# Matmul order in the PSUM residual sum inside mix_out's norms_last

A Trainium2 kernel in Tile, reviewed for correctness before it was run.

## The reference

~~~python
import math
import jax, jax.numpy as jnp
from jax import lax
import numpy as np
D_MODEL = 1024
BATCH = 1
SEQ = 256
DEPTH = 2
GRID_W = 64
CTX_LEN = 256
N_BRANCH = 4
BRANCH_W = 512
GDN_HEADS = 4
GDN_DK = 128
GDN_DV = 128
GDN_CHUNK = 64
SHORT_CONV = 5
CONF_KW = 31
CONF_GROUPS = 4
FFT_GROUPS = 4
SGU_CHUNK = 128
SGU_GROUPS = 4
MOE_GROUPS = 4
MOE_PER_GROUP = 4
N_EXPERTS = MOE_GROUPS * MOE_PER_GROUP
MOE_TOPK = 2
EXPERT_HIDDEN = 512
DN_ALPHA = (2 * DEPTH) ** 0.25
DN_BETA = (8 * DEPTH) ** -0.25
LN_EPS = 1e-6
OFF_Q = 0
OFF_K = OFF_Q + GDN_HEADS * GDN_DK
OFF_V = OFF_K + GDN_HEADS * GDN_DK
OFF_Z = OFF_V + GDN_HEADS * GDN_DV
OFF_A = OFF_Z + GDN_HEADS * GDN_DV
OFF_B = OFF_A + 2 * GDN_HEADS
OFF_CONF = OFF_B + 2 * GDN_HEADS
OFF_FFT = OFF_CONF + 2 * BRANCH_W
OFF_SGU = OFF_FFT + BRANCH_W
OFF_GATE = OFF_SGU + 2 * BRANCH_W
N_IN = OFF_GATE + N_BRANCH * D_MODEL
kernel_name = 'hybrid_gdn_conformer_fnet_sgu_hmoe'
def layer_norm(x, eps=LN_EPS):
    xf = x.astype(jnp.float32)
    mu = jnp.mean(xf, -1, keepdims=True)
    var = jnp.mean(jnp.square(xf - mu), -1, keepdims=True)
    return ((xf - mu) * lax.rsqrt(var + eps)).astype(x.dtype)
def affine_ln(x, g, b):
    return layer_norm(x) * g + b
def group_ln(x, g, b, groups):
    shp = x.shape
    y = layer_norm(x.reshape(*shp[:-1], groups, shp[-1] // groups)).reshape(shp)
    return y * g + b
def rms_norm(x, w, eps=LN_EPS):
    xf = x.astype(jnp.float32)
    return xf * lax.rsqrt(jnp.mean(jnp.square(xf), -1, keepdims=True) + eps) * w
def l2_normalize(x, eps=LN_EPS):
    xf = x.astype(jnp.float32)
    return xf * lax.rsqrt(jnp.sum(jnp.square(xf), -1, keepdims=True) + eps)
def modulate(x, shift, scale):
    return layer_norm(x) * (1 + scale) + shift
def depthwise_conv(x, w):
    k, ch = w.shape
    return lax.conv_general_dilated(x, w[:, None, :].astype(x.dtype), window_strides=(1,),
                                    padding=[(k // 2, k // 2)],
                                    dimension_numbers=('NWC', 'WIO', 'NWC'),
                                    feature_group_count=ch)
def sincos_2d(n, d):
    rows = n // GRID_W
    row = jnp.broadcast_to(jnp.arange(rows, dtype=jnp.float32)[:, None], (rows, GRID_W)).reshape(-1)
    col = jnp.broadcast_to(jnp.arange(GRID_W, dtype=jnp.float32)[None, :], (rows, GRID_W)).reshape(-1)
    quarter = d // 4
    omega = 1.0 / (10000.0 ** (jnp.arange(quarter, dtype=jnp.float32) / quarter))
    def enc(pos):
        ang = pos[:, None] * omega[None, :]
        return jnp.concatenate([jnp.sin(ang), jnp.cos(ang)], -1)
    return jnp.concatenate([enc(row), enc(col)], -1)
def gdn_chunk_scan(q, k, v, g, beta, s0):
    bsz, t, h, dk = q.shape
    dv = v.shape[-1]
    cs = GDN_CHUNK
    n = t // cs
    def to_chunks(a):
        a = a.reshape(bsz, n, cs, h, *a.shape[3:])
        return jnp.moveaxis(a, 3, 1)
    q, k, v, g, beta = (to_chunks(a) for a in (q, k, v, g, beta))
    gc = jnp.cumsum(g, axis=-1)
    incl = jnp.tril(jnp.ones((cs, cs), bool))
    strict = jnp.tril(jnp.ones((cs, cs), bool), -1)
    decay = jnp.exp(jnp.where(incl, gc[..., :, None] - gc[..., None, :], -jnp.inf))
    kb = k * beta[..., None]
    kk = jnp.einsum('bhnid,bhnjd->bhnij', kb, k) * decay
    a_mat = jnp.eye(cs, dtype=jnp.float32) + jnp.where(strict, kk, 0.0)
    rhs = jnp.concatenate([v * beta[..., None], kb * jnp.exp(gc)[..., None]], -1)
    sol = lax.linalg.triangular_solve(a_mat, rhs, left_side=True, lower=True, unit_diagonal=True)
    u, w = sol[..., :dv], sol[..., dv:]
    attn = jnp.einsum('bhnid,bhnjd->bhnij', q, k) * decay
    qg = q * jnp.exp(gc)[..., None]
    g_last = gc[..., -1]
    kd = k * jnp.exp(g_last[..., None] - gc)[..., None]
    def step(s, xs):
        w_n, u_n, qg_n, kd_n, attn_n, gl_n = xs
        v_new = u_n - jnp.einsum('bhcd,bhde->bhce', w_n, s)
        o_n = jnp.einsum('bhcd,bhde->bhce', qg_n, s) + jnp.einsum('bhij,bhje->bhie', attn_n, v_new)
        s = s * jnp.exp(gl_n)[..., None, None] + jnp.einsum('bhcd,bhce->bhde', kd_n, v_new)
        return s, o_n
    xs = tuple(jnp.moveaxis(a, 2, 0) for a in (w, u, qg, kd, attn, g_last))
    s_fin, o = lax.scan(step, s0, xs)
    o = o.transpose(1, 0, 3, 2, 4).reshape(bsz, t, h, dv)
    return o, s_fin
def gdn_inputs(p, conv_w, a_log, dt_bias):
    bsz, t, _ = p.shape
    qkv = jax.nn.silu(depthwise_conv(p[..., OFF_Q:OFF_Z], conv_w)).astype(jnp.float32)
    q = l2_normalize(qkv[..., OFF_Q:OFF_K].reshape(bsz, t, GDN_HEADS, GDN_DK)) * (GDN_DK ** -0.5)
    k = l2_normalize(qkv[..., OFF_K:OFF_V].reshape(bsz, t, GDN_HEADS, GDN_DK))
    v = qkv[..., OFF_V:OFF_Z].reshape(bsz, t, GDN_HEADS, GDN_DV)
    a = p[..., OFF_A:OFF_B].astype(jnp.float32).reshape(bsz, t, 2, GDN_HEADS)
    b = p[..., OFF_B:OFF_CONF].astype(jnp.float32).reshape(bsz, t, 2, GDN_HEADS)
    g = -jnp.exp(a_log.astype(jnp.float32)) * jax.nn.softplus(a + dt_bias.astype(jnp.float32))
    beta = jax.nn.sigmoid(b)
    return q, k, v, g, beta
def gdn_bidirectional(inputs, s0_f, s0_b):
    q, k, v, g, beta = inputs
    o_f, s_f = gdn_chunk_scan(q, k, v, g[:, :, 0], beta[:, :, 0], s0_f)
    flip = lambda a: jnp.flip(a, axis=1)
    o_b, s_b = gdn_chunk_scan(flip(q), flip(k), flip(v), flip(g[:, :, 1]), flip(beta[:, :, 1]), s0_b)
    return o_f + flip(o_b), s_f, s_b
def gdn_branch(o, p, norm_w):
    bsz, t = p.shape[:2]
    z = p[..., OFF_Z:OFF_A].astype(jnp.float32).reshape(bsz, t, GDN_HEADS, GDN_DV)
    y = rms_norm(o, norm_w.astype(jnp.float32)) * jax.nn.silu(z)
    return y.reshape(bsz, t, GDN_HEADS * GDN_DV).astype(p.dtype)
def conformer_branch(p, dw_w, dw_b, ln_g, ln_b):
    a, gt = jnp.split(p[..., OFF_CONF:OFF_FFT], 2, axis=-1)
    h = depthwise_conv(a * jax.nn.sigmoid(gt), dw_w) + dw_b
    return jax.nn.silu(group_ln(h, ln_g, ln_b, CONF_GROUPS))
def fourier_branch(p):
    bsz, t = p.shape[:2]
    h = p[..., OFF_FFT:OFF_SGU].astype(jnp.float32).reshape(bsz, t, FFT_GROUPS, BRANCH_W // FFT_GROUPS)
    y = jnp.fft.fft2(h, axes=(1, 3), norm='ortho').real
    return y.reshape(bsz, t, BRANCH_W).astype(p.dtype)
def sgu_branch(p, ln_g, ln_b, ws, bs):
    bsz, t = p.shape[:2]
    u, v = jnp.split(jax.nn.gelu(p[..., OFF_SGU:OFF_GATE]), 2, axis=-1)
    v = group_ln(v, ln_g, ln_b, SGU_GROUPS)
    vc = v.reshape(bsz, t // SGU_CHUNK, SGU_CHUNK, SGU_GROUPS, BRANCH_W // SGU_GROUPS)
    s = jnp.einsum('gpq,bnqgc->bnpgc', ws, vc) + bs.T[None, None, :, :, None]
    return u * s.reshape(bsz, t, BRANCH_W)
def token_mix_out(p, o_gdn, gdn_norm_w, conf_dw_w, conf_dw_b, conf_ln_g, conf_ln_b,
                  sgu_ln_g, sgu_ln_b, sgu_ws, sgu_bs, w_branch, w_out, b_out):
    bsz, t = p.shape[:2]
    branches = jnp.stack([gdn_branch(o_gdn, p, gdn_norm_w),
                          conformer_branch(p, conf_dw_w, conf_dw_b, conf_ln_g, conf_ln_b),
                          fourier_branch(p),
                          sgu_branch(p, sgu_ln_g, sgu_ln_b, sgu_ws, sgu_bs)], axis=2)
    proj = jnp.einsum('btiw,iwd->btid', branches, w_branch)
    gates = jax.nn.sigmoid(p[..., OFF_GATE:].reshape(bsz, t, N_BRANCH, D_MODEL))
    merged = jnp.sum(gates * proj, axis=2)
    return merged @ w_out + b_out
def hier_moe(h, rg_w, rg_b, re_w, re_b, w_gate, w_up, w_down):
    shp = h.shape
    tok = h.reshape(-1, shp[-1])
    glog = (tok @ rg_w + rg_b).astype(jnp.float32)
    gprob = jax.nn.softmax(glog, axis=-1)
    gsel = jnp.argmax(glog, axis=-1)
    gp = jnp.max(gprob, axis=-1, keepdims=True)
    elog = (tok @ re_w + re_b).astype(jnp.float32).reshape(-1, MOE_GROUPS, MOE_PER_GROUP)
    elog_sel = jnp.sum(elog * jax.nn.one_hot(gsel, MOE_GROUPS, dtype=jnp.float32)[:, :, None], axis=1)
    top_v, top_i = lax.top_k(elog_sel, MOE_TOPK)
    top_w = jax.nn.softmax(top_v, axis=-1) * gp
    eidx = gsel[:, None] * MOE_PER_GROUP + top_i
    comb = jnp.sum(jax.nn.one_hot(eidx, N_EXPERTS, dtype=jnp.float32) * top_w[..., None], axis=1)
    out = jnp.zeros(tok.shape, jnp.float32)
    for e in range(N_EXPERTS):
        hid = jax.nn.silu(tok @ w_gate[e]) * (tok @ w_up[e])
        out = out + comb[:, e:e + 1] * (hid @ w_down[e])
    return out.reshape(shp).astype(h.dtype)
def setup_inputs(seed: int = 0) -> dict:
    key = jax.random.key(seed)
    keys = jax.random.split(key, 48)
    counter = [0]
    def nk():
        k = keys[counter[0]]
        counter[0] += 1
        return k
    def nrm(shape, scale):
        return jax.random.normal(nk(), shape, jnp.float32) * scale
    L, D = DEPTH, D_MODEL
    x = nrm((BATCH, SEQ, D), 1.0)
    c = nrm((BATCH, D), 1.0)
    ctx = nrm((BATCH, CTX_LEN, D), 1.0)
    c_ctx = nrm((D,), 1.0)
    w_mod = nrm((L, D, 6 * D), 0.5 * D ** -0.5)
    b_mod = nrm((L, 6 * D), 0.02)
    w_in = nrm((L, D, N_IN), D ** -0.5)
    b_in = nrm((L, N_IN), 0.02)
    gdn_conv_w = nrm((L, SHORT_CONV, OFF_Z), SHORT_CONV ** -0.5)
    gdn_a_log = jnp.log(jax.random.uniform(nk(), (L, 2, GDN_HEADS), jnp.float32, 1.0, 16.0))
    dt = jnp.exp(jax.random.uniform(nk(), (L, 2, GDN_HEADS), jnp.float32, math.log(1e-3), math.log(1e-1)))
    gdn_dt_bias = dt + jnp.log(-jnp.expm1(-dt))
    gdn_norm_w = 1.0 + nrm((L, GDN_DV), 0.02)
    conf_dw_w = nrm((L, CONF_KW, BRANCH_W), CONF_KW ** -0.5)
    conf_dw_b = nrm((L, BRANCH_W), 0.02)
    conf_ln_g = 1.0 + nrm((L, BRANCH_W), 0.02)
    conf_ln_b = nrm((L, BRANCH_W), 0.02)
    sgu_ln_g = 1.0 + nrm((L, BRANCH_W), 0.02)
    sgu_ln_b = nrm((L, BRANCH_W), 0.02)
    sgu_ws = nrm((L, SGU_GROUPS, SGU_CHUNK, SGU_CHUNK), 0.5 * SGU_CHUNK ** -0.5)
    sgu_bs = 1.0 + nrm((L, SGU_GROUPS, SGU_CHUNK), 0.02)
    w_branch = nrm((L, N_BRANCH, BRANCH_W, D), DN_BETA * BRANCH_W ** -0.5)
    w_out = nrm((L, D, D), DN_BETA * D ** -0.5)
    b_out = nrm((L, D), 0.02)
    ln1_g = 1.0 + nrm((L, D), 0.02)
    ln1_b = nrm((L, D), 0.02)
    ln2_g = 1.0 + nrm((L, D), 0.02)
    ln2_b = nrm((L, D), 0.02)
    router_group_w = nrm((L, D, MOE_GROUPS), D ** -0.5)
    router_group_b = nrm((L, MOE_GROUPS), 0.01)
    router_expert_w = nrm((L, D, N_EXPERTS), D ** -0.5)
    router_expert_b = nrm((L, N_EXPERTS), 0.01)
    expert_w_gate = nrm((L, N_EXPERTS, D, EXPERT_HIDDEN), D ** -0.5)
    expert_w_up = nrm((L, N_EXPERTS, D, EXPERT_HIDDEN), D ** -0.5)
    expert_w_down = nrm((L, N_EXPERTS, EXPERT_HIDDEN, D), DN_BETA * EXPERT_HIDDEN ** -0.5)
    return {'x': x, 'c': c, 'ctx': ctx, 'c_ctx': c_ctx, 'w_mod': w_mod, 'b_mod': b_mod,
            'w_in': w_in, 'b_in': b_in, 'gdn_conv_w': gdn_conv_w, 'gdn_a_log': gdn_a_log,
            'gdn_dt_bias': gdn_dt_bias, 'gdn_norm_w': gdn_norm_w, 'conf_dw_w': conf_dw_w,
            'conf_dw_b': conf_dw_b, 'conf_ln_g': conf_ln_g, 'conf_ln_b': conf_ln_b,
            'sgu_ln_g': sgu_ln_g, 'sgu_ln_b': sgu_ln_b, 'sgu_ws': sgu_ws, 'sgu_bs': sgu_bs,
            'w_branch': w_branch, 'w_out': w_out, 'b_out': b_out, 'ln1_g': ln1_g, 'ln1_b': ln1_b,
            'ln2_g': ln2_g, 'ln2_b': ln2_b, 'router_group_w': router_group_w,
            'router_group_b': router_group_b, 'router_expert_w': router_expert_w,
            'router_expert_b': router_expert_b, 'expert_w_gate': expert_w_gate,
            'expert_w_up': expert_w_up, 'expert_w_down': expert_w_down}
def reference(x, c, ctx, c_ctx, w_mod, b_mod, w_in, b_in, gdn_conv_w, gdn_a_log, gdn_dt_bias, gdn_norm_w,
              conf_dw_w, conf_dw_b, conf_ln_g, conf_ln_b, sgu_ln_g, sgu_ln_b, sgu_ws, sgu_bs,
              w_branch, w_out, b_out, ln1_g, ln1_b, ln2_g, ln2_b, router_group_w, router_group_b,
              router_expert_w, router_expert_b, expert_w_gate, expert_w_up, expert_w_down):
    bsz, n_lat, d = x.shape
    h_lat = x + sincos_2d(n_lat, d).astype(x.dtype)[None]
    h_ctx = ctx
    s_zero = jnp.zeros((bsz, GDN_HEADS, GDN_DK, GDN_DV), jnp.float32)
    for l in range(DEPTH):
        last = l == DEPTH - 1
        mod_lat = jnp.split((jax.nn.silu(c) @ w_mod[l] + b_mod[l])[:, None, :], 6, axis=-1)
        mod_ctx = jnp.split((jax.nn.silu(c_ctx) @ w_mod[l] + b_mod[l])[None, None, :], 6, axis=-1)
        mix_w = (gdn_norm_w[l], conf_dw_w[l], conf_dw_b[l], conf_ln_g[l], conf_ln_b[l],
                 sgu_ln_g[l], sgu_ln_b[l], sgu_ws[l], sgu_bs[l], w_branch[l], w_out[l], b_out[l])
        moe_w = (router_group_w[l], router_group_b[l], router_expert_w[l], router_expert_b[l],
                 expert_w_gate[l], expert_w_up[l], expert_w_down[l])
        p_lat = modulate(h_lat, mod_lat[0], mod_lat[1]) @ w_in[l] + b_in[l]
        p_ctx = modulate(h_ctx, mod_ctx[0], mod_ctx[1]) @ w_in[l] + b_in[l]
        gdn_c = gdn_inputs(p_ctx, gdn_conv_w[l], gdn_a_log[l], gdn_dt_bias[l])
        o_ctx, s_f, s_b = gdn_bidirectional(gdn_c, s_zero, s_zero)
        gdn_l = gdn_inputs(p_lat, gdn_conv_w[l], gdn_a_log[l], gdn_dt_bias[l])
        o_lat, _, _ = gdn_bidirectional(gdn_l, s_f, s_b)
        y_lat = token_mix_out(p_lat, o_lat, *mix_w)
        h_lat = affine_ln(DN_ALPHA * h_lat + mod_lat[2] * y_lat, ln1_g[l], ln1_b[l])
        m_lat = hier_moe(modulate(h_lat, mod_lat[3], mod_lat[4]), *moe_w)
        h_lat = affine_ln(DN_ALPHA * h_lat + mod_lat[5] * m_lat, ln2_g[l], ln2_b[l])
        if not last:
            y_ctx = token_mix_out(p_ctx, o_ctx, *mix_w)
            h_ctx = affine_ln(DN_ALPHA * h_ctx + mod_ctx[2] * y_ctx, ln1_g[l], ln1_b[l])
            m_ctx = hier_moe(modulate(h_ctx, mod_ctx[3], mod_ctx[4]), *moe_w)
            h_ctx = affine_ln(DN_ALPHA * h_ctx + mod_ctx[5] * m_ctx, ln2_g[l], ln2_b[l])
    return h_lat
_drawn_inputs = setup_inputs
def setup_inputs(seed=0):
    import zlib
    import numpy as np
    out = dict(_drawn_inputs(seed))
    spreads = {}
    factors = {'ctx': 8.0,
     'c_ctx': 8.0,
     'b_mod': 6.8,
     'b_in': 8.0,
     'gdn_a_log': 8.0,
     'gdn_dt_bias': 6.122,
     'gdn_norm_w': 64.0,
     'conf_dw_b': 8.0,
     'conf_ln_g': 64.0,
     'conf_ln_b': 64.0,
     'sgu_ln_g': 22.201,
     'sgu_ln_b': 32.16,
     'sgu_ws': 3.967,
     'sgu_bs': 27.291,
     'b_out': 8.0,
     'router_group_b': 25.793,
     'router_expert_b': 37.366}
    for name, (base, spread) in spreads.items():
        noise = np.random.default_rng([zlib.crc32(name.encode()), seed]).standard_normal(out[name].shape)
        drawn = base * np.exp(spread * noise) if base else spread * noise
        out[name] = __import__('jax').numpy.asarray(drawn.astype(out[name].dtype))
    for name, factor in factors.items():
        out[name] = (out[name] * factor).astype(out[name].dtype)
    return out
~~~

## The kernel before

This version passed the check below.

Parts that the change does not touch are left out, as marked.

~~~python
import itertools
import math
from contextlib import ExitStack
import numpy as np
import concourse.bass as bass
import concourse.tile as tile
from concourse import mybir
F32 = mybir.dt.float32
F32R = mybir.dt.float32r
BF16 = mybir.dt.bfloat16
I32 = mybir.dt.int32
AF = mybir.ActivationFunctionType
ALU = mybir.AluOpType
AX = mybir.AxisListType
P = 128
D = 1024
KD = 8
NL = 2
NE = 16
EH = 512
SEQ = 256
EPS = 1e-6
ALPHA = (2 * NL) ** 0.25
PAIRS = ((0, 3), (1, 2))
STEPS = ((0, 0), (1, 0), (1, 1), (0, 1))
O_Q, O_K, O_V, O_Z, O_AB, O_CONF, O_FFT, O_SGU, O_GATE, O_END = (
    0, 512, 1024, 1536, 2048, 2064, 3088, 3600, 4624, 8720)
PART = (("b_cm", 68), ("conv_w", 60), ("norm_w", 1), ("dw_w", 124), ("dw_b", 4), ("cln_g", 4), ("cln_b", 4),
        ("sln_g", 4), ("sln_b", 4), ("b_out", 8))
ROWS = (("dt", 8), ("alog", 8), ("b_ab", 16))
KINDS = ([int(c) for c in "11" "10110101101010"], [int(c) for c in "00" "10101010000000"])
# ... lines 32 to 39 left out
SLOT_RANK = [slot_ranks(k) for k in KINDS]
# ... lines 41 to 46 left out
PO, NP_ = offsets(PART)
RO, NR_ = offsets(ROWS)
CONST = (("mB", 192), ("A", 512), ("A16", 256), ("mB16", 32), ("nodiag", 64), ("I16", 16), ("bd", 4),
         ("half", 2), ("lvl", 128), ("first4", 4), ("key0", 16), ("hoff", 1))
CO, NC_ = offsets(CONST)
CONSTB = (("identb", 128), ("negE", 192), ("posI", 64), ("U", 128), ("meta", 36), ("iota", 128), ("cap", 32))
CB, NCB_ = offsets(CONSTB)
CONSTF = (("cs", 128), ("ct", 256), ("st", 256))
CF, NCF_ = offsets(CONSTF)
# ... lines 56 to 110 left out
def layout(i):
# ... lines 112 to 141 left out
    c = constants()
    f["ident"] = np.eye(P, dtype=np.float32)
    f["const"], f["constb"], f["constf"] = pack(c, CONST), pack(c, CONSTB), pack(c, CONSTF)
    wall = np.concatenate([wi[:, :, :O_AB], wi[:, :, O_CONF:]], 2)
# ... lines 146 to 158 left out
class Build:
    RINGS = dict(w=("w", WB), wh=("wh", 4), wl=("wl", 4),
# ... lines 161 to 163 left out
    RINGS_G = dict(vo=("vo", 6), E1=("e1", 3), G1=("e1", 3), G16=("e1", 3), E16=("e1", 3),
                   **{n: ("d2", D2) for n in ("W", "R", "RT", "t1", "vn", "tmp", "o2", "KQ", "Rx", "Ux", "vns", "XU", "wsT", "sbs", "vln")},
                   attnT=("attnT", 2), ZT=("ZT", 2), ktok=("ktok", 2), S=("S", 1), qk=("qk", 1), cx=("cx", 1), RU=("RU", 1), RTU=("RTU", 1), ktmp=("ktmp", 1), k16=("k16", 1), kn16=("kn16", 1))
    RINGS_X = dict(xh=("xh", 1), xl=("xl", 1), merged=("merged", 1), yT=("merged", 1))
    RINGS_W = dict(w2=("w2", 6), xTh=("xT", 4), xTl=("xT", 4), rowt4=("xT", 4), hid=("hid", 2), hidT=("hidT", 2), rowt2=("hidT", 2), ix=("ix", 1), ixd=("ixd", 1), h=("h", 1),
# ... lines 169 to 177 left out
    def sb(self, shape, tag, dtype=F32):
# ... lines 179 to 186 left out
        return pool.tile(list(shape), dtype, tag=ring, name=self.nm(tag), bufs=bufs)
    def ps(self, tag="mm"):
        return self.psum.tile([P, 512], F32, tag=tag, name=self.nm("ps" + tag), bufs=4)
# ... lines 190 to 204 left out
    def run(self):
        tc = self.tc
        with ExitStack() as ctx:
            self.base = ctx.enter_context(tc.tile_pool(name="sb", bufs=1))
            self.poolX = ctx.enter_context(tc.tile_pool(name="x", bufs=1))
            self.poolG = self.poolW = None
            self.psum = ctx.enter_context(tc.tile_pool(name="ps", bufs=4, space=bass.MemoryType.PSUM))
# ... lines 212 to 216 left out
    def tr(self, out, in_, p=0):
        self.nc.tensor.transpose(out, in_, self.ident[p:p + in_.shape[0], p:p + in_.shape[0]])
    def tt(self, out, a, b, op=ALU.mult, eng=None):
        (eng or self.nc.vector).tensor_tensor(out, a, b, op)
    def act(self, out, in_, func=AF.Copy, **k):
        self.nc.scalar.activation(out, in_, func, **k)
    def setup(self):
# ... lines 224 to 238 left out
        nc.vector.memset(self.onesb, 1.0)
        self.ident = self.sb([P, P], "ident")
        self.const = self.sb([P, NC_], "const")
        self.constb = self.sb([P, NCB_], "constb", BF16)
# ... lines 243 to 247 left out
        for s in (1, 0):
# ... lines 249 to 253 left out
            if s == 1:
                nc.gpsimd.dma_start(self.ident, self.a["ident"])
    def late(self, dst, src):
        self.tc.keep_in_program_order(self.nc.sync.dma_start(dst, src))
    def setup2(self):
# ... lines 259 to 266 left out
        self.idr = self.sb([4, 4], "idr", F32R)
        self.act(self.idr, self.ident[0:4, 0:4])
    def wload(self, src):
        t = self.sb([P, D], "w")
# ... lines 271 to 324 left out
    def mod_group(self, pt, t, g, k):
        m = g % 2
        self.mm(pt[32 * g:32 * g + 32, :], self.silc[:, k, :], t[:, 512 * m:512 * m + 512],
                k == 0, k == KD - 1, tile_position=(0, 32 * g), skip_group_check=True)
    def mod_mm(self, pt, l, b, hf, k, ring):
        t = self.mod_tile(l, b, hf, k, ring)
# ... lines 331 to 493 left out
    def qk_norm(self, grp, raws, nseg):
        nc = self.nc
        nt = 256 * nseg
        T = nt // 128
# ... lines 498 to 533 left out
    def ab(self, l):
# ... lines 535 to 580 left out
        A = self.c("A").rearrange("p (k n) -> p k n", k=4)
# ... lines 582 to 614 left out
    def gdn_base(self):
        nc = self.nc
        U = self.sb([P, 16, 32], "Ux")
# ... lines 618 to 645 left out
        Q = self.sb([P, 512], "Ux")
        nc.vector.transpose(Q, U.rearrange("p c i -> p (c i)"))
        Qv = Q.rearrange("p (c g r) -> p g c r", c=16, g=2)
        R = self.sb([P, 512], "Ux")
# ... lines 650 to 658 left out
        RT = self.sb([P, 512], "Ux")
# ... lines 660 to 665 left out
    def gdn_pair(self, tp, need_o, home=None):
# ... lines 667 to 672 left out
        A = self.c("A").rearrange("p (k i) -> p k i", k=4)
# ... lines 674 to 679 left out
        XU = self.sb([P, 512], "XU")
# ... lines 681 to 683 left out
        for k in range(nk):
            G = self.sb([P, 4, 64], "G1")
# ... lines 686 to 691 left out
            E = self.sb([P, 4, 64], "E1")
# ... lines 693 to 698 left out
        R, RT = self.sb([P, 512], "Rx"), self.sb([P, 512], "Rx")
# ... lines 700 to 705 left out
        def blockmm(pt, f, first):
            for hf, x in blocks:
                s, c = slice(64 * hf, 64 * hf + 64), slice(64 * x, 64 * x + 64)
                a, b = f(x)
                self.mm(pt[s, c], a[s, c], b[s, c], first, True, skip_group_check=True, tile_position=(64 * hf, 64 * hf))
        for s in range(2):
            pt = self.ps("g")
            self.mm(pt, self.cb("identb"), self.cb("posI")[:, None, :].to_broadcast([P, 8, 64]), True, False, skip_group_check=True)
            blockmm(pt, lambda x: (XU, R), False)
            W = self.sb([P, 512], "W")
            self.tt(W.rearrange("p (x i) -> p x i", x=8), pt.rearrange("p (x i) -> p x i", x=8), lvl[:, s, None, :].to_broadcast([P, 8, 64]))
            if s == 0:
# ... lines 718 to 724 left out
                R, RT = Rn, RTn
            else:
                p2 = self.ps("g")
                blockmm(p2, lambda x: (W, RT) if x < 4 else (RT, W), True)
                ZT = place(1, "ZT")
# ... lines 730 to 739 left out
    def gdn_scan(self, seg, prs, S, need_o, need_s):
        nc = self.nc
        for s in range(4):
            pr, hfF = STEPS[s]
            R = prs[pr]
# ... lines 745 to 778 left out
            if upd:
# ... lines 780 to 788 left out
                if first:
                    S = self.sb([P, 2, 4, 128], "S")
# ... lines 791 to 823 left out
    def gdn(self, l, last):
        self.gdn_base()
        self.op = {}
        S = None
        for seg in (1, 0):
# ... lines 829 to 834 left out
            S = self.gdn_scan(seg, prs, S, need_o, seg == 1)
            self.dump(f"S{l}", S)
    def rms_z(self, l, nt):
        nc = self.nc
        T = nt // 128
# ... lines 840 to 909 left out
    def conf_post(self, nt, c):
# ... lines 911 to 915 left out
        T = nt // 128
# ... lines 917 to 945 left out
    def fourier(self, l, nt):
# ... lines 947 to 951 left out
        S = nt // 256
        def project(c):
            pt = self.proj(l, 24 + c, nt)
            x = self.sb([P, 512], "ca")[:, :nt]
            self.act(x, pt, AF.Identity, bias=self.bias(24 + c), scale=1.0)
            return x
        def channels(x):
            As = []
            for s in range(S):
                p1 = self.ps()
                for u in range(2):
                    self.mm(p1[:, 128 * u:128 * u + 128], x[:, 256 * s + u:256 * s + 256:2], cs, True, True)
                A = self.sb([P, 2, 2, 128], "fA")
                pv = p1[:, 0:256].rearrange("p (u n) -> p u n", u=2)
                nc.gpsimd.memset(A[:, :, 1, 0:65:64], 0.0)
                self.act(A[:, :, 0, 0:65], pv[:, :, 0:65])
                self.act(A[:, :, 0, 65:128], pv[:, :, 1:64])
                self.act(A[:, :, 1, 1:64], pv[:, :, 65:128])
                self.act(A[:, :, 1, 65:128], pv[:, :, 65:128], AF.Copy, scale=-1.0)
                As.append(A)
            return As
        def times(As):
            p2 = self.ps()
            pv = p2[:, :nt].rearrange("p (u s t) -> p u s t", u=2, s=S)
            for s, A in enumerate(As):
                for u in range(2):
                    self.mm(pv[:, u, s], A[:, u, 0], ct[:, u], True, False)
                    self.mm(pv[:, u, s], A[:, u, 1], st[:, u], False, True)
            y = self.sb([P, 512], "ev")[:, :nt]
            yv = y.rearrange("p (s u t) -> p s u t", s=S, u=2)
            od = self.sb([P, 512], "fA")[:, :nt // 2]
            self.act(od, p2[:, nt // 2:nt])
            ov = od.rearrange("p (s t) -> p s t", s=S)
            self.tt(yv[:, :, 0], pv[:, 0], ov, ALU.add)
            self.tt(yv[:, :, 1], pv[:, 0], ov, ALU.subtract)
            b = self.sb([P, 2, 512], "br", F32R)
            self.hilo(b[:, :, :nt], y)
            return b
        br = []
        x = project(0)
        for c in range(4):
            xn = project(c + 1) if c < 3 else None
            As = channels(x)
            if c == 3:
                self.conf_in(l, nt, (0,))
            br.append(times(As))
            x = xn
        return br
    def sgu(self, l, nt):
        nc = self.nc
        T = nt // 128
        wst = self.sb([P, 512], "wsT")
        nc.gpsimd.dma_start(wst, self.a["wsT"][l])
        wsT = wst.rearrange("p (g q) -> p g q", g=4)
        sbs = self.sb([P, 4, 128], "sbs")
        nc.gpsimd.dma_start(sbs.rearrange("p g q -> p (g q)"), self.a["sbs"][l].partition_broadcast(P))
        pw = self.ps()
        self.mm(pw, self.ones, wst, True, True)
        pwv = pw.rearrange("p (g q) -> p g q", g=4)
        for c in range(4):
            nc.vector.scalar_tensor_tensor(sbs[:, c], pwv[:, c], self.pp("sln_b")[:, c:c + 1], sbs[:, c], op0=ALU.mult, op1=ALU.add)
        def gelu(i):
            pt = self.proj(l, 28 + i, nt)
            v = self.sb([P, 512], "ca")[:, :nt]
            self.act(v, pt, AF.Gelu_apprx_tanh, bias=self.bias(28 + i), scale=1.0)
            return v
        br = []
        v = gelu(4)
        for c in range(4):
            u = gelu(c)
            vln = self.sb([P, 4, 128], "vln")
            p2 = self.ps()
            for tt in range(T):
                self.tr(p2[:, 128 * tt:128 * tt + 128], v[:, 128 * tt:128 * tt + 128])
            st = self.sb([P, 4, 6], "sst")
            ag = self.sb([P, 4, 2], "sag")
            rs = self.sb([P, 4], "srs")[:, :T]
            for tt in range(T):
                nc.vector.bn_stats(st[:, tt], p2[:, 128 * tt:128 * tt + 128])
                nc.vector.bn_aggr(ag[:, tt], st[:, tt])
            self.rsq(rs, ag[:, :T, 1], 1.0, EPS, nc.gpsimd)
            nm = self.sb([P, 4], "snm")[:, :T]
            nc.vector.scalar_tensor_tensor(nm, ag[:, :T, 0], -1.0, rs, op0=ALU.mult, op1=ALU.mult)
            for tt in range(T):
                self.act(vln[:, tt, :], p2[:, 128 * tt:128 * tt + 128], AF.Identity, bias=nm[:, tt:tt + 1], scale=rs[:, tt:tt + 1])
            if c < 3:
                v = gelu(5 + c)
            p1 = self.ps()
            for tt in range(T):
                self.mm(p1[:, 128 * tt:128 * tt + 128], vln[:, tt, :], wsT[:, c, :], True, True)
            x = self.sb([P, 512], "ev")[:, :nt]
            xv = x.rearrange("p (t q) -> p t q", t=T)
            nc.vector.scalar_tensor_tensor(xv, p1[:, :nt].rearrange("p (t q) -> p t q", t=T), self.pp("sln_g")[:, c:c + 1],
                                           sbs[:, c, None, :].to_broadcast([P, T, 128]), op0=ALU.mult, op1=ALU.add)
            self.tt(x, x, u)
            b = self.sb([P, 2, 512], "br", F32R)
            self.hilo(b[:, :, :nt], x)
            br.append(b)
        return br
    def merge(self, l, i, br, nt, first):
        nc = self.nc
        for dt in range(8):
            if dt % 2 == 0:
                bw = self.split(self.wload(self.a["wbr"][l, i, dt // 2]))
            pg = self.proj(l, 36 + 8 * i + dt, nt)
            th = self.sb([P, 512], "cth")[:, :nt]
            self.act(th, pg, AF.Tanh, bias=self.hbg[:, l, 4 + 8 * i + dt:5 + 8 * i + dt], scale=0.5)
            pp = self.ps()[:, :nt]
            bh, bl = bw[dt % 2]
            for k in range(4):
                s = slice(128 * k, 128 * k + 128)
                self.mm3(pp, bh[:, s], bl[:, s], br[k][:, 0, :nt], br[k][:, 1, :nt], k == 0, k == 3)
            m = self.merged[:, dt, :nt]
            if first:
                nc.vector.scalar_tensor_tensor(m, th, 1.0, pp, op0=ALU.add, op1=ALU.mult)
            else:
                t = self.sb([P, 512], "mt")[:, :nt]
                nc.vector.scalar_tensor_tensor(t, th, 1.0, pp, op0=ALU.add, op1=ALU.mult)
                self.tt(m, m, t, ALU.add)
            self.conf_step(nt, {2: 6, 3: 6, 0: 6}.get(i, 0))
            if i != 1:
                self.pump(1)
    def row(self, l, kind, i, r, tag="rowt4"):
        t = self.sb([P, D], tag)
        src = self.a["big"][l, i] if kind == "big" else self.mods[l][r, D * i:D * i + D]
        self.nc.gpsimd.dma_start(t, src.partition_broadcast(P))
        return t
    def router_fold(self, l, s):
        nc = self.nc
        rw = self.rw.rearrange("p (k n) -> p k n", k=KD)
        shift, scale = self.modT[l][:, 3, :, s], self.modT[l][:, 4, :, s]
        w = self.sb([P, KD, 20], "rwf") if s else rw
        c = self.sb([P, 20], f"rwc{s}")
        t = self.sb([P, 256], "xm")
        part = t[:, 160:200].rearrange("p (i n) -> p i n", i=2)
        tv = t[:, 0:160].rearrange("p (k n) -> p k n", k=KD)
        self.tt(tv, rw, shift[:, :, None].to_broadcast([P, KD, 20]))
        nc.vector.tensor_reduce(part[:, 0], tv.rearrange("p k n -> p n k"), AX.X, ALU.add)
        self.tt(w, rw, scale[:, :, None].to_broadcast([P, KD, 20]))
        nc.vector.tensor_reduce(part[:, 1], w.rearrange("p k n -> p n k"), AX.X, ALU.add)
        pt = self.ps()
        self.mm(pt[:, 0:40], self.ones, t[:, 160:200], True, True)
        self.tt(c, pt[:, 0:20], self.rb, ALU.add)
        nc.vector.scalar_tensor_tensor(w, pt[:, None, 20:40].to_broadcast([P, KD, 20]), -1.0 / D, w, op0=ALU.mult, op1=ALU.add)
        return w, c
    def mix_out(self, l, ntt):
        nc = self.nc
        nt = 128 * ntt
        ns = ntt // 2
        self.meta = self.sb([P, 4, 16, 9], "meta", BF16)
        stat = self.cb("meta").rearrange("p (t c) -> p t c", t=4)
        nc.gpsimd.tensor_copy(self.meta[:, :ntt], stat[:, :ntt, None, :].to_broadcast([P, ntt, 16, 9]))
        self.h = self.sb([P, 4, D], "h")
        for tt in range(ntt):
            self.load_h(l, tt, self.h[:, tt], nc.gpsimd)
        mh = self.sb([P, KD, 512], "xh", F32R)
        ml = self.sb([P, KD, 512], "xl", F32R)
        for k in range(KD):
            self.act(mh[:, k, :nt], self.merged[:, k, :nt])
            self.tt(ml[:, k, :nt], self.merged[:, k, :nt], mh[:, k, :nt].bitcast(F32), ALU.subtract)
        s1 = self.sb([P, KD, 2], "ys1")
        s2 = self.sb([P, KD, 2], "ys2")
        m2 = self.modT[l][:, 2]
        nc.vector.tensor_scalar(s1, m2, 0.5 / ALPHA, None, op0=ALU.mult)
        nc.vector.scalar_tensor_tensor(s2, m2, 1.0 / ALPHA, self.pp("b_out")[:, :, None].to_broadcast([P, KD, 2]), op0=ALU.mult, op1=ALU.mult)
        g1, b1 = self.row(l, "big", 0, 0), self.row(l, "big", 1, 0)
        ms = [(self.row(l, "mod", 3, s, "rowt2" if s else "rowt4"), self.row(l, "mod", 4, s, "rowt2" if s else "rowt4")) for s in range(ns)]
        yT = self.sb([P, KD, 512], "yT")
        def wout(s):
            c = slice(256 * s, 256 * s + 256)
            for dt in range(KD):
                hs = self.split(self.wload(self.a["wout"][l, dt]), pool=s == 0 and ns == 2)
                pt = self.ps()[:, :256]
                for k in range(KD):
                    wh, wl = hs[k // 4]
                    q = slice(128 * (k % 4), 128 * (k % 4) + 128)
                    self.mm3(pt, wh[:, q], wl[:, q], mh[:, k, c], ml[:, k, c], k == 0, k == KD - 1)
                self.act(yT[:, dt, c], pt, AF.Identity, scale=s1[:, dt, s:s + 1], bias=s2[:, dt, s:s + 1])
        fold = self.fold
        plog = self.ps("g")
        self.lg = self.sb([P, 4, 20], "lg")
        def norms(tt):
            h1 = self.h[:, tt]
            x = self.sb([P, D], "xm")
            for q in range(2):
                pt = self.ps()
                for k in range(4):
                    self.tr(pt[:, 128 * k:128 * k + 128], yT[:, 4 * q + k, 128 * tt:128 * tt + 128])
                c = slice(512 * q, 512 * q + 512)
                self.tt(x[:, c], h1[:, c], pt, ALU.add)
            mu, rs = self.norm_stats(x, f"a{tt % 2}", self.epsa)
            nc.vector.scalar_tensor_tensor(x, x, mu, g1, op0=ALU.subtract, op1=ALU.mult)
            nc.vector.scalar_tensor_tensor(h1, x, rs, b1, op0=ALU.mult, op1=ALU.add)
            mu, rs = self.norm_stats(h1, f"b{tt % 2}")
            return x, mu, rs, ALU.subtract
        def norms_last():
            pts = []
            for tt in (0, 1):
                pts.append([self.ps("g" if tt == 0 else "mm") for _ in range(2)])
                for q, pt in enumerate(pts[tt]):
                    self.mm(pt, self.ident, self.h[:, tt, 512 * q:512 * q + 512], True, False, skip_group_check=True)
                    for k in range(4):
                        self.mm(pt[:, 128 * k:128 * k + 128], yT[:, 4 * q + k, 128 * tt:128 * tt + 128], self.ident, False, True, skip_group_check=True)
            x0, x1 = self.sb([P, D], "xm"), self.sb([P, D], "xm")
            mu, rs = self.norm_stats(pts[0], "a0", self.epsa)
            nm1, rs1 = self.norm_sums(pts[1], 0, self.epsa, x1, self.h[:, 1])
            for q in range(2):
                c = slice(512 * q, 512 * q + 512)
                nc.vector.scalar_tensor_tensor(x0[:, c], pts[0][q], mu, g1[:, c], op0=ALU.subtract, op1=ALU.mult)
            nc.vector.scalar_tensor_tensor(self.h[:, 0], x0, rs, b1, op0=ALU.mult, op1=ALU.add)
            nc.vector.scalar_tensor_tensor(x1, x1, nm1, g1, op0=ALU.add, op1=ALU.mult)
            nc.vector.scalar_tensor_tensor(self.h[:, 1], x1, rs1, b1, op0=ALU.mult, op1=ALU.add)
            return [(x, *self.norm_sums(self.h[:, tt], tt, self.eps, None, x), ALU.add) for tt, x in enumerate((x0, x1))]
        def modulate(tt, x, mu, rs, op):
            m3, m4 = ms[tt // 2]
            nc.vector.scalar_tensor_tensor(x, self.h[:, tt], mu, m4, op0=op, op1=ALU.mult)
            nc.vector.scalar_tensor_tensor(x, x, rs, m3, op0=ALU.mult, op1=ALU.add)
            nc.gpsimd.dma_start(self.h2s[128 * tt:128 * tt + 128, :], x)
        def logits(tt, rs):
            rw, c = fold[tt // 2]
            hT = self.sb([P, KD, P], "h2Tt")
            for q in range(2):
                pt = self.ps()
                for k in range(4):
                    self.tr(pt[:, 128 * k:128 * k + 128], self.h[:, tt, 512 * q + 128 * k:512 * q + 128 * k + 128])
                self.act(hT[:, 4 * q:4 * q + 4, :].rearrange("p k t -> p (k t)"), pt)
            for k in range(KD):
                self.mm(plog[:, 20 * tt:20 * tt + 20], hT[:, k, :], rw[:, k, :], k == 0, k == KD - 1)
            nc.vector.scalar_tensor_tensor(self.lg[:, tt], plog[:, 20 * tt:20 * tt + 20], rs, c, op0=ALU.mult, op1=ALU.add)
        xs = {}
        if ns == 2:
            wout(1)
            for tt in (2, 3):
                xs[tt] = norms(tt)
                modulate(tt, *xs[tt])
        wout(0)
        xs[0], xs[1] = norms_last()
        for tt in range(2, ntt):
            logits(tt, xs[tt][2])
        self.pump(1)
        for tt in (0, 1):
            modulate(tt, *xs[tt])
        for tt in (0, 1):
            logits(tt, xs[tt][2])
        self.pump(3)
        self.h2t = [xs[0][0], xs[1][0]]
        self.dump(f"h1_{l}", self.h[:, :ntt])
    def route(self, l, ntt):
        nc = self.nc
        T = ntt
        v = nc.vector
        lg = self.lg
        gl = lg[:, :T, 0:4]
        s4 = lambda n: self.sb([P, 4, 4], n)[:, :T]
        s1 = lambda n: self.sb([P, 4], n)[:, :T]
        b4 = lambda ap: ap[:, :, None].to_broadcast([P, T, 4])
        f4 = self.c("first4")[:, None, :].to_broadcast([P, T, 4])
        def onehot(x, mx, tag):
            o, m = s4(tag), s1(tag + "m")
            v.tensor_tensor(o, x, b4(mx), ALU.is_equal)
            v.tensor_tensor(o, o, f4, ALU.mult)
            v.tensor_reduce(m, o, AX.X, ALU.max)
            v.tensor_tensor(o, o, b4(m), ALU.is_equal)
            return o
        gmx = s1("gmx")
        v.tensor_reduce(gmx, gl, AX.X, ALU.max)
        ohg = onehot(gl, gmx, "ohg")
        tmp = self.sb([P, 4, 16], "rt3")[:, :T]
        v.tensor_tensor(tmp.rearrange("p t (g j) -> p t g j", g=4), lg[:, :T, 4:20].rearrange("p t (g j) -> p t g j", g=4),
                        ohg[:, :, :, None].to_broadcast([P, T, 4, 4]), ALU.mult)
        es = s4("es")
        v.tensor_reduce(es, tmp.rearrange("p t (g j) -> p t j g", g=4), AX.X, ALU.add)
        v1, v2 = s1("v1"), s1("v2")
        v.tensor_reduce(v1, es, AX.X, ALU.max)
        oh1 = onehot(es, v1, "oh1")
        v.scalar_tensor_tensor(es, oh1, -1e30, es, op0=ALU.mult, op1=ALU.add)
        v.tensor_reduce(v2, es, AX.X, ALU.max)
        oh2 = onehot(es, v2, "oh2")
        o12 = s4("o12")
        v.tensor_tensor(o12, oh1, oh2, ALU.add)
        sel = self.sb([P, 4, 16], "selb", BF16)[:, :T]
        v.tensor_tensor(sel.rearrange("p t (g j) -> p t g j", g=4), ohg[:, :, :, None].to_broadcast([P, T, 4, 4]),
                        o12[:, :, None, :].to_broadcast([P, T, 4, 4]), ALU.mult)
        pc = self.ps()
        for tt in range(T):
            for u in range(tt + 1):
                self.mm(pc[:, 16 * tt:16 * tt + 16], self.cb("U") if u == tt else self.onesb, sel[:, u, :], u == 0, u == tt)
        for u in range(T):
            self.mm(pc[:, 64:80], self.onesb, sel[:, u, :], u == 0, u == T - 1)
        posm1 = self.sb([P, 4, 16], "posp")
        v.scalar_tensor_tensor(posm1[:, :T], pc[:, :16 * T].rearrange("p (t e) -> p t e", t=T), 1.0, sel, op0=ALU.add, op1=ALU.mult)
        posm = self.sb([P, 4, 2], "posm")
        v.tensor_scalar(posm[:, :T], posm1[:, :T, 0:2], -1.0, None, op0=ALU.add)
        self.ix, self.m3 = self.sb([P, 16, 2], "ix", I32), self.sb([P, 16, 3], "m3")
        stat = self.stat = self.cb("meta").rearrange("p (t c) -> p t c", t=4)
        self.slots([posm[:, :T, e] for e in range(2)], [stat] * 2, T, self.ix[:, 0:2], self.m3[:, 0:2], not KINDS[l][0])
        cnt = self.sb([P, 16], "cnt")
        v.scalar_tensor_tensor(cnt, pc[:, 64:80], 16.0, self.c("key0"), op0=ALU.mult, op1=ALU.add)
        self.rt = gl, gmx, v1, v2, oh1, oh2, ohg, pc, cnt, posm1
    def rank(self, l):
        v = self.nc.vector
        pc, key = self.rt[-3:-1]
        iota = self.cb("iota")[:, 0:16]
        t3 = self.sb([P, 16, 16], "rt3")
        v.tensor_tensor(t3, key[:, None, :].to_broadcast([P, 16, 16]), key[:, :, None].to_broadcast([P, 16, 16]), ALU.is_gt)
        rank = self.rk = self.sb([P, 16], "rank")
        v.tensor_reduce(rank, t3, AX.X, ALU.add)
        pm = self.sb([P, 16, 16], "rt3")
        v.tensor_tensor(pm, rank[:, None, :].to_broadcast([P, 16, 16]), iota[:, :, None].to_broadcast([P, 16, 16]), ALU.is_equal)
        t3 = self.sb([P, 16, 16], "rt3")
        v.tensor_tensor(t3, pm, pc[:, None, 64:80].to_broadcast([P, 16, 16]), ALU.mult)
        cs = self.cs = self.sb([P, 16], "cs")
        v.tensor_reduce(cs, t3, AX.X, ALU.add)
        v.tensor_tensor(cs, cs, self.cb("cap")[:, 16 * l:16 * l + 16], ALU.subtract)
        mx = self.sb([P, 1], "mx")
        v.tensor_reduce(mx, cs, AX.X, ALU.max)
        self.mxi = self.sb([P, 1], "mxi", I32)
        v.tensor_scalar(self.mxi, mx, 128.0, None, op0=ALU.add)
        t3 = self.sb([P, 16, 16], "rt3")
        v.tensor_tensor(t3, pm, iota[:, None, :].to_broadcast([P, 16, 16]), ALU.mult)
        self.perm = self.sb([P, 16], "perm")
        v.tensor_reduce(self.perm, t3, AX.X, ALU.add)
        self.permi = self.sb([P, 16], "permi", I32)
        v.tensor_copy(self.permi, self.perm)
    def by_rank(self, T):
        v = self.nc.vector
        oh1, oh2, ohg = self.rt[4:7]
        posm1 = self.rt[-1]
        b2 = lambda ap: ap[:, None, :, :].to_broadcast([P, 2, T, 16])
        iota = self.cb("iota")[:, 0:16]
        oe = self.sb([P, 2, 4, 16], "oe")[:, :, :T]
        for i, o in enumerate((oh1, oh2)):
            v.tensor_tensor(oe[:, i].rearrange("p t (g j) -> p t g j", g=4), ohg[:, :, :, None].to_broadcast([P, T, 4, 4]),
                            o[:, :, None, :].to_broadcast([P, T, 4, 4]), ALU.mult)
        t2 = self.sb([P, 2, 4, 16], "rt3")[:, :, :T]
        r12 = self.sb([P, 2, 2, 4], "r12")[:, :, :, :T]
        v.tensor_tensor(t2, oe, b2(posm1[:, :T]), ALU.mult)
        v.tensor_reduce(r12[:, 0], t2, AX.X, ALU.add)
        v.tensor_tensor(t2, oe, self.rk[:, None, None, :].to_broadcast([P, 2, T, 16]), ALU.mult)
        v.tensor_reduce(r12[:, 1], t2, AX.X, ALU.add)
        v.tensor_tensor(oe, iota[:, None, None, :].to_broadcast([P, 2, T, 16]), r12[:, 1, :, :, None].to_broadcast([P, 2, T, 16]), ALU.is_equal)
        v.tensor_tensor(t2, oe, r12[:, 0, :, :, None].to_broadcast([P, 2, T, 16]), ALU.mult)
        ps = self.posm = self.sb([P, 4, 16], "poss")
        v.scalar_tensor_tensor(ps[:, :T], t2[:, 0], -1.0, t2[:, 1], op0=ALU.add, op1=ALU.add)
        return oe
    def weights(self, T, oe):
        nc = self.nc
        v = nc.vector
        s4 = lambda n: self.sb([P, 4, 4], n)[:, :T]
        s1 = lambda n: self.sb([P, 4], n)[:, :T]
        b4 = lambda ap: ap[:, :, None].to_broadcast([P, T, 4])
        gl, gmx, v1, v2 = self.rt[:4]
        stat = self.stat
        tmp = self.sb([P, 4, 16], "rt3")[:, :T]
        gs = s1("gs")
        ex = s4("gex")
        v.tensor_tensor(ex, gl, b4(gmx), ALU.subtract)
        nc.scalar.activation(ex, ex, AF.Exp)
        e2, rc = s1("re2"), s1("rrc")
        v.tensor_tensor(e2, v2, v1, ALU.subtract)
        nc.scalar.activation(e2, e2, AF.Exp)
        v.tensor_reduce(gs, ex, AX.X, ALU.add)
        v.reciprocal(gs, gs)
        v.tensor_scalar(rc, e2, 1.0, None, op0=ALU.add)
        v.reciprocal(rc, rc)
        v.tensor_tensor(rc, rc, gs, ALU.mult)
        v.tensor_tensor(e2, rc, e2, ALU.mult)
        mt = self.meta[:, :T]
        v.tensor_scalar(mt[..., 5], oe[:, 1, :T], -256.0, None, op0=ALU.add)
        for i, w in enumerate((rc, e2)):
            v.tensor_tensor(oe[:, i, :T], oe[:, i, :T], w[:, :, None].to_broadcast([P, T, 16]), ALU.mult)
        v.tensor_tensor(tmp, oe[:, 0, :T], oe[:, 1, :T], ALU.add)
        v.tensor_copy(mt[..., 6], tmp)
        for j in (6, 7):
            v.tensor_tensor(tmp, tmp, mt[..., j], ALU.subtract)
            v.tensor_copy(mt[..., j + 1], tmp)
    def excess(self, l):
        v = self.nc.vector
        iota = self.cb("iota")
        ov, o2 = self.sb([P, 16], "ov"), self.sb([P, 16], "ov2")
        v.tensor_scalar(ov, self.cs, 0.5, None, op0=ALU.is_gt)
        for lim in (128.5, 256.5, 384.5):
            v.tensor_scalar(o2, self.cs, lim, None, op0=ALU.is_gt)
            v.tensor_tensor(ov, ov, o2, ALU.add)
        cum = self.sb([P, 16], "cum")
        t3 = self.sb([P, 16, 16], "rt3")
        v.tensor_tensor(t3, iota[:, None, 0:16].to_broadcast([P, 16, 16]), iota[:, 0:16, None].to_broadcast([P, 16, 16]), ALU.is_le)
        v.tensor_tensor(t3, t3, ov[:, None, :].to_broadcast([P, 16, 16]), ALU.mult)
        v.tensor_reduce(cum, t3, AX.X, ALU.add)
        t8 = self.sb([P, 8, 16], "rt3")
        of = self.of = self.sb([P, 3, 8], "of")
        c8 = lambda ap: ap[:, None, :].to_broadcast([P, 8, 16])
        v.tensor_tensor(t8, c8(cum), iota[:, 0:8, None].to_broadcast([P, 8, 16]), ALU.is_le)
        v.tensor_reduce(of[:, 0], t8, AX.X, ALU.add)
        v.tensor_tensor(t8, t8, c8(ov), ALU.mult)
        v.tensor_reduce(of[:, 1], t8, AX.X, ALU.add)
        v.tensor_tensor(of[:, 1], iota[:, 0:8], of[:, 1], ALU.subtract)
        v.tensor_scalar(of[:, 0], of[:, 0], 15.0, None, op0=ALU.min)
        v.tensor_tensor(t8, iota[:, None, 0:16].to_broadcast([P, 8, 16]), of[:, 0, :, None].to_broadcast([P, 8, 16]), ALU.is_equal)
        t9 = self.sb([P, 8, 16], "rt3")
        v.tensor_tensor(t9, t8, c8(self.cb("cap")[:, 16 * l:16 * l + 16]), ALU.mult)
        v.tensor_reduce(of[:, 2], t9, AX.X, ALU.add)
        v.scalar_tensor_tensor(of[:, 1], of[:, 1], 128.0, of[:, 2], op0=ALU.mult, op1=ALU.add)
# ... lines 1355 to 1389 left out
    def light_hid(self, xT, wsrc):
        pgu = []
        for n in ("expert_w_gate", "expert_w_up"):
            pt = self.ps()
            for u in range(4):
                w = self.wload2(wsrc(n, u))
                for kk in range(2):
                    k = 2 * u + kk
                    for c in range(2):
                        o = 512 * kk + 256 * c
                        self.mm(pt[64 * c:64 * c + 64, 0:256], xT[:, k % 4, 64 * (k // 4):64 * (k // 4) + 64], w[:, o:o + 256],
                                k == 0, k == KD - 1, tile_position=(0, 64 * c), skip_group_check=True)
            pgu.append(pt)
        hid = self.sb([P, EH], "hid")[:, 0:256]
# ... lines 1404 to 1411 left out
    def light_out(self, hT, wsrc, w, ix, T):
        py = self.ps()
        for k in range(4):
            t = self.wload2(wsrc("expert_w_down", k))
            o = 128 * (k % 2) + 64 * (k // 2)
            for c in range(2):
                self.mm(py[64 * c:64 * c + 64, :], hT[:, o:o + 64], t[:, 512 * c:512 * c + 512], k == 0, k == 3,
                        tile_position=(0, 64 * c), skip_group_check=True)
        y = self.sb([P, D], "ye")[:, 0:512]
        self.act(y, py, AF.Copy, scale=w)
# ... lines 1422 to 1500 left out
    def moe(self, l, ntt):
        nc, tc = self.nc, self.tc
        T = ntt
# ... lines 1504 to 1598 left out
        for k in range(2 + T // 2):
            for q in range(2):
                pt = self.ps()
                self.mm(pt, self.ident[0:4, k:k + 1].to_broadcast([4, P]), rcs[q][0:4], True, True)
                self.act(rc[:, k, 512 * q:512 * q + 512], pt)
        g2, b2 = rc[:, 0], rc[:, 1]
# ... lines 1605 to 1657 left out
    def layer(self, l):
# ... lines 1659 to 1668 left out
        with tc.tile_pool(name=f"g{l}", bufs=1) as self.poolG:
# ... lines 1670 to 1685 left out
        with tc.tile_pool(name=f"w{l}", bufs=1) as self.poolW:
# ... lines 1687 to 1690 left out
def kernel(**inputs):
# ... lines 1692 to 1696 left out
    for n, v in arrs.items():
        arrays[f"in_{n}_dram"] = v
        a[n] = nc.dram_tensor(f"in_{n}_dram", v.shape, mybir.dt.from_np(v.dtype), kind="ExternalInput").ap()
    out = nc.dram_tensor("out_0_dram", (SEQ, D), F32, kind="ExternalOutput").ap()
# ... lines 1701 to 1705 left out
~~~

## The change

For the two latent token tiles, `norms_last` forms residual plus projected output directly in PSUM, so no separate vector add is needed before the normalisation. The new order first transposes the four 128-column blocks of `yT` into a bank by multiplying with the identity. It then adds the residual `self.h` with one 512-column identity matmul that closes the accumulation. The sum and the number of matmuls stay as they were.

~~~diff
--- before.py
+++ after.py
@@ -1148,11 +1148,11 @@
             pts = []
             for tt in (0, 1):
                 pts.append([self.ps("g" if tt == 0 else "mm") for _ in range(2)])
                 for q, pt in enumerate(pts[tt]):
-                    self.mm(pt, self.ident, self.h[:, tt, 512 * q:512 * q + 512], True, False, skip_group_check=True)
                     for k in range(4):
-                        self.mm(pt[:, 128 * k:128 * k + 128], yT[:, 4 * q + k, 128 * tt:128 * tt + 128], self.ident, False, True, skip_group_check=True)
+                        self.mm(pt[:, 128 * k:128 * k + 128], yT[:, 4 * q + k, 128 * tt:128 * tt + 128], self.ident, True, False, skip_group_check=True)
+                    self.mm(pt, self.ident, self.h[:, tt, 512 * q:512 * q + 512], False, True, skip_group_check=True)
             x0, x1 = self.sb([P, D], "xm"), self.sb([P, D], "xm")
             mu, rs = self.norm_stats(pts[0], "a0", self.epsa)
             nm1, rs1 = self.norm_sums(pts[1], 0, self.epsa, x1, self.h[:, 1])
             for q in range(2):
~~~

## The check

The check is the build for the chip, then a run in the instruction-level simulator with its race detector on. The run must end, and the outputs must be finite and agree with the reference within bounds. The ways it can end:

A. it passes
B. a data race: two accesses to the same memory (SBUF, PSUM or DRAM) that nothing orders, a PSUM bank conflict among them
C. a semaphore race: a wait that different increments can meet, or an increment or clear that is not ordered with a wait and can change what the wait sees
D. deadlock or hang: instructions wait on each other for ever, whether the build finds the cycle, the simulator stops, or the run times out
E. NaN or inf turns up in an output or on the way
F. wrong values: finite, but they differ from the reference by more than the check allows
G. a read of memory that was never written or still holds another tile's data, or an access out of bounds
H. the build refuses the kernel: no space, an operand or instruction that the hardware rules do not allow, or a check of the builder such as low-precision accumulation
I. the chip stops the program with an error

## The review, before the run

**Least trusted place: start flags in one bank.** Each `pt` is a `[P, 512]` F32 tile, which is 2 KiB per partition and so exactly one bank. The old code opened the bank once with the full-width `self.h` matmul (`True, False`). Four slice matmuls with `False, True` then added to columns that all had their written-bits set.

The new code issues four matmuls with `True, False` on `pt[:, 128 * k:128 * k + 128]`, then one full-width matmul with `False, True`. The Trainium skill's page "PSUM — Partial Sum Buffer" says a starting matmul clears the written-bits of the whole 2 KiB bank over the quadrants it writes, not only those of its own columns. The data stays, and a later non-starting matmul adds where the bit is set and overwrites where it is clear.

One bank, step by step, with all 128 partitions and hence all four quadrants written:

- k=0: the bank's bits are cleared; columns 0–127 are written and their bits set.
- k=1: the bank's bits are cleared, 0–127 included; only 128–255 are set.
- k=2: only 256–383 are set.
- k=3: only 384–511 are set.
- Residual matmul, no start, columns 0–511: it overwrites 0–383 with plain `h` and adds only in 384–511.

Each token tile has two banks (q=0,1). The output term survives in columns 384–511 and 896–1023 and is lost in the other 768 of 1024. This affects tt=0 and tt=1 in both layers, because `xs[0], xs[1] = norms_last()` runs unconditionally. These are the rows that become the kernel's output.

**Size of the error.** `yT` carries `s1*pt + s2`, the gated mixer output divided by ALPHA. The inputs scale `gdn_norm_w`, `conf_ln_g` and `conf_ln_b` by 64, so this term is not small beside `h`. Dropping it from three quarters of the columns also shifts the mean and variance from `norm_stats(pts[0], ...)` and `norm_sums(pts[1], ...)`. Router logits and both later layer norms inherit the error. No tolerance would hide it.

**Would a check stop it?** Every changed call passes `skip_group_check=True`, so the group check does not object. Shapes and dtypes are those of the old calls: an F32 128×128 stationary operand, and a moving width of 128 or 512.

**Does other code rely on per-slice starts?** `times` finishes each start/accumulate pair before the next start in the bank. `plog` and `pc` finish one group before opening the next. `light_hid` interleaves groups on different 64-partition halves, which are different quadrants. The 32-row groups of `mod_group` are one quadrant each. `blockmm` with `first=False` follows a full-bank opening. None opens a second group on the same quadrants while an earlier one still has to add.

**Checked and safe:**

- Ordering: all five matmuls run on the tensor engine in order, and the readers of `pts` depend on the tile. No engine or new pair of accesses is added.
- PSUM slots: two "g" and two "mm" tiles as before, with four buffers per tag, so no new slot wait.
- `yT` is fully written by `wout(0)` for columns 0–255 before use; `self.h[:, tt]` is loaded earlier and overwritten only after the sums are read.
- Uninitialised reads: every column of `pt` is written, so NaN from unwritten memory cannot appear. The overwritten values are finite `h`.
- Variance stays positive because `h` alone is a non-degenerate row.
- Semaphores are generated by the framework; the diff adds none.
- Routing changes with the wrong values, but `excess` clamps its expert index; a secondary failure there is unlikely.

The one escape would be a simulator that clears bits only for the written columns, but it follows the PSUM written-bits.

A 3%, B 1%, C 0.5%, D 0.5%, E 1%, F 92%, G 1%, H 0.5%, I 0.5%.

Forecast: F

## The result

The version gave wrong values.

~~~text
output 0 (1, 256, 1024): relative error 1.135e+00 (under 2e-2 is asked for); farthest at (0, 154, 389): 10.02006721496582 for -1.1944479942321777
~~~

## The repair

A later version passed the same check. Against the failing version:

~~~diff
--- before.py
+++ after.py
@@ -1144,19 +1144,19 @@
             nc.vector.scalar_tensor_tensor(h1, x, rs, b1, op0=ALU.mult, op1=ALU.add)
             mu, rs = self.norm_stats(h1, f"b{tt % 2}")
             return x, mu, rs, ALU.subtract
         def norms_last():
             pts = []
             for tt in (0, 1):
                 pts.append([self.ps("g" if tt == 0 else "mm") for _ in range(2)])
                 for q, pt in enumerate(pts[tt]):
                     for k in range(4):
-                        self.mm(pt[:, 128 * k:128 * k + 128], yT[:, 4 * q + k, 128 * tt:128 * tt + 128], self.ident, True, False, skip_group_check=True)
+                        self.mm(pt[:, 128 * k:128 * k + 128], yT[:, 4 * q + k, 128 * tt:128 * tt + 128], self.ident, k == 0, False, skip_group_check=True)
                     self.mm(pt, self.ident, self.h[:, tt, 512 * q:512 * q + 512], False, True, skip_group_check=True)
             x0, x1 = self.sb([P, D], "xm"), self.sb([P, D], "xm")
             mu, rs = self.norm_stats(pts[0], "a0", self.epsa)
             nm1, rs1 = self.norm_sums(pts[1], 0, self.epsa, x1, self.h[:, 1])
             for q in range(2):
                 c = slice(512 * q, 512 * q + 512)
                 nc.vector.scalar_tensor_tensor(x0[:, c], pts[0][q], mu, g1[:, c], op0=ALU.subtract, op1=ALU.mult)
             nc.vector.scalar_tensor_tensor(self.h[:, 0], x0, rs, b1, op0=ALU.mult, op1=ALU.add)
             nc.vector.scalar_tensor_tensor(x1, x1, nm1, g1, op0=ALU.add, op1=ALU.mult)
~~~

## Why

**The fault.** In `norms_last`, each `pt` is a `[P, 512]` F32 tile, which is one 2 KiB PSUM bank. The changed slice matmul passes `True, False` on every trip of `for k in range(4)`, so it starts an accumulation group four times in one bank. All four matmuls write all 128 partitions, hence all four quadrants. The residual matmul follows with `False, True` over all 512 columns and is meant to add.

A start does not act only on the columns it writes. The Trainium skill's page "PSUM — Partial Sum Buffer" says that it clears the written-bits, but not the data, of the whole bank on the quadrants written. A matmul without a start adds where the bit is set and overwrites where it is clear.

Per bank:

| Matmul | Bits set afterwards |
|---|---|
| k=0 | columns 0–127 |
| k=1 | 128–255 only |
| k=2 | 256–383 only |
| k=3 | 384–511 only |
| residual | overwrites 0–383, adds in 384–511 |

Each token tile uses two banks. Of 1024 channels, 768 hold `self.h` alone, and only 384–511 and 896–1023 hold the intended sum. All values are finite and every column is written, so nothing is reported before the comparison with the reference.

The wrong row then goes into `norm_stats(pts[0], ...)` or `norm_sums(pts[1], ...)`. The mean and variance are those of a mixed row, so channels whose own sum survived also come out wrong. The reported farthest element fits this. Row 154 belongs to tile `tt=1`, and channel 389 lies in the surviving range 384–511, yet it differs: `10.02006721496582 for -1.1944479942321777`. The wrong rows also pass through routing, the experts and two layers. The message does not show how much of the 1.135 relative error each of these contributes.

**The repair.** One argument changes: `True` becomes `k == 0`. The first slice matmul clears the bank and sets columns 0–127. The next three do not start; they find their columns' bits clear, overwrite whatever was there and set those bits. When the residual matmul arrives, all 512 columns are marked, so it adds everywhere.

This is a cure. It restores the lost terms themselves, and it is the arrangement the same page gives for several groups sharing a bank: a start on the first matmul only, with disjoint columns. The repaired version passed the same check.

**What had nothing to do with it.** The repair keeps the new order, with the slices first and the residual last, so the reordering alone was not the fault. Moving the residual took the start off the one matmul that covered the whole bank, and the four slice matmuls then each received one. `skip_group_check=True` stands on all the calls in the passing, failing and repaired versions. It does not cause the wrong values.

**What is not settled.** The body of `self.mm` is left out; that its two booleans are start and stop is read from calls such as `k == 0, k == KD - 1`. No intermediate value of `pt` is printed, so the per-column picture comes from the rule and the code, not from a dump. What the check would say without `skip_group_check=True` is not run.

## On a chip

The fault would do the same harm on trn2: the PSUM page reports, as measured on silicon, that a start clears the written-bits of the whole bank over the written quadrants, so the residual would overwrite three quarters of each sum. It also says that no error is raised, so only a comparison with a reference would show it. This kernel itself was not run on a chip.

## The review in hindsight

The review forecast the right letter and named the cause that the repair removes. The deciding step was to follow the written-bits matmul by matmul through one bank, ending in "it overwrites 0–383 with plain `h` and adds only in 384–511". It also looked at six other places where several groups share a bank and gave a reason why each is safe, which set the changed loop apart from them.

Its remark that dropping the term "also shifts the mean and variance" helps to read the result. The farthest element, channel 389, lies in a column range where the sum itself survived, so the loss of its own term in `norms_last` does not explain it; the shifted statistics can, and so can the mixing of channels in the experts and the second layer.

The review rested the size of the error on the scaled inputs without a numeric estimate. The measured 1.135 against the 2e-2 asked for bears out its conclusion.

## What to carry to other kernels

When accumulating matmuls into one PSUM bank are reordered, follow the written-bits of the whole bank, not just of the slice each matmul writes. A start flag on a later slice unmarks every earlier slice on the same quadrants, and the next matmul without a start that writes those columns overwrites them, silently where the calls pass `skip_group_check=True` as here. In each use of the bank where a matmul must still add to an earlier slice after a later one is written, put the start on the first matmul issued to each bank and quadrant and on no later one there, and let the other disjoint columns find their bits clear. Where slices of one bank each start on the same quadrants, check whether any matmul must still add to an earlier slice after a later one has started; if so, the earlier sum is lost.
